# Full-depth low-order query operand for the stick-breaking scores, with SBUF slots rebalanced to make room

A Trainium2 kernel in Tile, reviewed for correctness before it was run.

## The reference

~~~python
import jax, jax.numpy as jnp
from jax import lax
import numpy as np
D_MODEL = 1024
BATCH = 1
SEQ = 1024
DEPTH = 2
MIX_WIDTH = D_MODEL
POOL_WIDTH = D_MODEL // 4
SG_WIDTH = D_MODEL // 4
SB_WIDTH = D_MODEL // 2
POOL_WINDOWS = (2, 4, 8, 16)
N_POOL_GROUPS = len(POOL_WINDOWS)
POOL_GW = POOL_WIDTH // N_POOL_GROUPS
CHUNK = 128
SG_HEADS = 4
SG_HD = SG_WIDTH // SG_HEADS
SB_HD = 64
SB_HEADS = SB_WIDTH // SB_HD
Q_BLOCK = 128
IN_COLS = POOL_WIDTH + 2 * SG_WIDTH + 3 * SB_WIDTH
D_FF = 4 * D_MODEL
EPS = 1e-6
kernel_name = "hybrid_pool_sgmlp_stickbreak_block"
def rms_norm(x, g):
    xf = x.astype(jnp.float32)
    y = xf * lax.rsqrt(jnp.mean(xf * xf, axis=-1, keepdims=True) + EPS)
    return (y * g.astype(jnp.float32)).astype(x.dtype)
def pool_mixer(h, w_grp, scale):
    B, S, _ = h.shape
    hf = h.astype(jnp.float32)
    cs = jnp.cumsum(hf, axis=1)
    t = jnp.arange(S)
    pooled = []
    for gi, w in enumerate(POOL_WINDOWS):
        c = cs[..., gi * POOL_GW:(gi + 1) * POOL_GW]
        lag = jnp.pad(c, ((0, 0), (w, 0), (0, 0)))[:, :S]
        cnt = jnp.minimum(t + 1, w).astype(jnp.float32)[None, :, None]
        pooled.append((c - lag) / cnt)
    d = (jnp.concatenate(pooled, axis=-1) - hf).astype(h.dtype)
    d = d.reshape(B, S, N_POOL_GROUPS, POOL_GW)
    y = jnp.einsum('bsgc,gcd->bsgd', d, w_grp).reshape(B, S, POOL_WIDTH)
    return y * scale
def spatial_gate(z, g_norm, w_s, b_s):
    B, S, _ = z.shape
    u, v = z[..., :SG_WIDTH], z[..., SG_WIDTH:]
    v = rms_norm(v, g_norm)
    v = v.reshape(B, S // CHUNK, CHUNK, SG_HEADS, SG_HD)
    mask = jnp.tril(jnp.ones((CHUNK, CHUNK), dtype=w_s.dtype))
    sv = jnp.einsum('hts,bnshc->bnthc', w_s * mask, v)
    sv = sv + b_s.T[None, None, :, :, None]
    return u * sv.reshape(B, S, SG_WIDTH)
def stick_breaking_attention(q, k, v):
    B, S, _ = q.shape
    nb = S // Q_BLOCK
    q = q.reshape(B, S, SB_HEADS, SB_HD).transpose(0, 2, 1, 3)
    k = k.reshape(B, S, SB_HEADS, SB_HD).transpose(0, 2, 1, 3)
    v = v.reshape(B, S, SB_HEADS, SB_HD).transpose(0, 2, 1, 3)
    qb = q.reshape(B, SB_HEADS, nb, Q_BLOCK, SB_HD).transpose(2, 0, 1, 3, 4)
    inv_sqrt_d = 1.0 / np.sqrt(SB_HD).astype(np.float32)
    tk = jnp.arange(S)
    def block(args):
        i, qi = args
        z = jnp.einsum('bhqd,bhkd->bhqk', qi, k).astype(jnp.float32) * inv_sqrt_d
        tq = i * Q_BLOCK + jnp.arange(Q_BLOCK)
        causal = (tk[None, :] < tq[:, None])[None, None]
        log_beta = jax.nn.log_sigmoid(z)
        log_1m = jnp.where(causal, jax.nn.log_sigmoid(-z), 0.0)
        after = lax.cumsum(log_1m, axis=3, reverse=True) - log_1m
        a = jnp.where(causal, jnp.exp(log_beta + after), 0.0)
        return jnp.einsum('bhqk,bhkd->bhqd', a.astype(v.dtype), v)
    out = lax.map(block, (jnp.arange(nb), qb))
    return out.transpose(1, 0, 3, 2, 4).reshape(B, S, SB_WIDTH)
def setup_inputs(seed: int = 0) -> dict:
    key = jax.random.key(seed)
    ks = jax.random.split(key, 16)
    f32 = jnp.float32
    nrm = lambda k, shape, s: jax.random.normal(k, shape, f32) * s
    return {
        "x": jax.random.normal(ks[0], (BATCH, SEQ, D_MODEL), f32),
        "norm1": 1.0 + nrm(ks[1], (DEPTH, D_MODEL), 0.02),
        "w_in": nrm(ks[2], (DEPTH, D_MODEL, IN_COLS), D_MODEL ** -0.5),
        "pool_w": nrm(ks[3], (DEPTH, N_POOL_GROUPS, POOL_GW, POOL_GW), POOL_GW ** -0.5),
        "pool_scale": 1.0 + nrm(ks[4], (DEPTH, POOL_WIDTH), 0.02),
        "sg_norm": 1.0 + nrm(ks[5], (DEPTH, SG_WIDTH), 0.02),
        "sg_w": nrm(ks[6], (DEPTH, SG_HEADS, CHUNK, CHUNK), 0.5 * CHUNK ** -0.5),
        "sg_b": 1.0 + nrm(ks[7], (DEPTH, SG_HEADS, CHUNK), 0.1),
        "w_out": nrm(ks[8], (DEPTH, MIX_WIDTH, D_MODEL), MIX_WIDTH ** -0.5),
        "norm2": 1.0 + nrm(ks[9], (DEPTH, D_MODEL), 0.02),
        "w_up": nrm(ks[10], (DEPTH, D_MODEL, D_FF), D_MODEL ** -0.5),
        "w_down": nrm(ks[11], (DEPTH, D_FF, D_MODEL), 0.5 * D_FF ** -0.5),
        "final_norm": 1.0 + nrm(ks[12], (D_MODEL,), 0.02),
    }
def reference(x, norm1, w_in, pool_w, pool_scale, sg_norm, sg_w, sg_b, w_out, norm2, w_up, w_down, final_norm):
    c1 = POOL_WIDTH
    c2 = c1 + 2 * SG_WIDTH
    c3 = c2 + SB_WIDTH
    c4 = c3 + SB_WIDTH
    for l in range(DEPTH):
        h = rms_norm(x, norm1[l])
        proj = h @ w_in[l]
        a_in, b_in = proj[..., :c1], proj[..., c1:c2]
        q, k, v = proj[..., c2:c3], proj[..., c3:c4], proj[..., c4:]
        ya = pool_mixer(a_in, pool_w[l], pool_scale[l])
        yb = spatial_gate(jax.nn.gelu(b_in), sg_norm[l], sg_w[l], sg_b[l])
        yc = stick_breaking_attention(q, k, v)
        x = x + jnp.concatenate([ya, yb, yc], axis=-1) @ w_out[l]
        h = rms_norm(x, norm2[l])
        x = x + jnp.square(jax.nn.relu(h @ w_up[l])) @ w_down[l]
    return rms_norm(x, final_norm)
_drawn_inputs = setup_inputs
def setup_inputs(seed=0):
    import zlib
    import numpy as np
    out = dict(_drawn_inputs(seed))
    spreads = {}
    factors = {'norm1': 3.154, 'pool_scale': 6.15, 'sg_norm': 8.0, 'norm2': 4.087, 'final_norm': 2.892}
    for name, (base, spread) in spreads.items():
        noise = np.random.default_rng([zlib.crc32(name.encode()), seed]).standard_normal(out[name].shape)
        drawn = base * np.exp(spread * noise) if base else spread * noise
        out[name] = __import__('jax').numpy.asarray(drawn.astype(out[name].dtype))
    for name, factor in factors.items():
        out[name] = (out[name] * factor).astype(out[name].dtype)
    return out
~~~

## The kernel before

This version passed the check below.

~~~python
from contextlib import ExitStack
import concourse.bass as bass
import concourse.tile as tile
from concourse import mybir
from concourse.masks import make_identity
F32 = mybir.dt.float32
F32R = mybir.dt.float32r
AF = mybir.ActivationFunctionType
ALU = mybir.AluOpType
PSUM = bass.MemoryType.PSUM
NOSYNC = mybir.DependencyClass.NoSync
P = 128
S = 1024
D = 1024
KT = D // P
CH = 512
NB = S // P
DEPTH = 2
NFT = 32
GRP = 4
NS = 4
NA = 8
NBIG = 4
BLK = (15, 11, 7, 3)
POOL_STEPS = 8
POOL_FROM = 22
PACED = 24
W_EARLY = 400
EVAC_EARLY = 400
TAIL = ((1, 0, 512), (0, 0, 256), (0, 256, 256))
OUT_POOL = (2, 5, 6)
EPS = 1e-6
WINDOWS = ((2, 4), (8, 16))
PADW = 16
GELU_A = 0.044715
GELU_B = 1.5957691216057308
ISQ = 0.125
C_N1 = 0
C_N2 = C_N1 + DEPTH * KT
C_NF = C_N2 + DEPTH * KT
C_PS = C_NF + KT
C_IC = C_PS + DEPTH * 2
C_END = C_IC + 2 * PADW
def trunk_kernel(tc, xT, w_in, w_out, w_up, w_down, pool_w, sgw, sgb, sgn, cst, outT):
    nc = tc.nc
    with ExitStack() as ctx:
        per = ctx.enter_context(tc.tile_pool(name="per", bufs=1))
        pps = ctx.enter_context(tc.tile_pool(name="pps", bufs=1, space=PSUM))
        ident = per.tile([P, P], F32, name="ident")
        make_identity(nc, ident)
        ones = per.tile([P, 2], F32, name="ones")
        nc.vector.memset(ones, 1.0)
        mhalf = per.tile([P, 4], F32, name="mhalf")
        nc.vector.memset(mhalf, -0.5)
        warm = per.tile([P, 2], F32, name="warm")
        nc.scalar.activation(warm, ones, AF.Sigmoid)
        cs = per.tile([P, C_END], F32, name="cs")
        nc.sync.dma_start(cs, cst)
        uid = [0]
        def nm(s):
            uid[0] += 1
            return f"{s}_{uid[0]}"
        def t512(tag, bufs, dt=F32, pool=None):
            return (pool or per).tile([P, CH], dt, tag=tag, name=nm(tag), bufs=bufs)
        def tmp():
            return t512("tmp", 4)
        def psj():
            return pps.tile([P, CH], F32, tag="pj", name=nm("pj"), bufs=2)
        misc = [None]
        def psm():
            return misc[0]()
        xh, xl, rbc, rst = {}, {}, {}, {}
        acc = {}
        def early(n):
            return tc.high_priority(offset=n)
        def split(hi, lo, src):
            nc.scalar.copy(hi, src)
            nc.vector.tensor_sub(lo, src, hi.bitcast(F32))
        def put_x(k, c, src, gain):
            g = cs[:, gain + k : gain + k + 1]
            h = t512("xh", 16, F32R)
            nc.scalar.activation(h, src, AF.Copy, scale=g)
            lo = t512("xl", 16, F32R)
            nc.vector.scalar_tensor_tensor(
                out=lo, in0=src, scalar=g, in1=h.bitcast(F32), op0=ALU.mult, op1=ALU.subtract
            )
            xh[k, c], xl[k, c] = h, lo
        def add_sq(k, c, src, two=None):
            if k == 0:
                acc[c] = []
            new = len(acc[c]) <= int(two is not None)
            if new:
                acc[c].append(t512("th", 2, F32, two) if acc[c] else t512("rbc", 3))
            a = acc[c][k % len(acc[c])]
            sq = a if new else tmp()
            if two is None or k % 2:
                nc.scalar.activation(sq, src, AF.Square)
            else:
                nc.gpsimd.tensor_mul(sq, src, src)
            if not new:
                (nc.vector if two is not None and k % 2 else nc.gpsimd).tensor_add(a, a, sq)
        def rms_col(c):
            rst[c] = inv_rms([[a[:, b * P : (b + 1) * P] for a in acc[c]] for b in range(4)])
        def inv_rms(blocks):
            ps = psm()
            n = len(blocks)
            for b, parts in enumerate(blocks):
                for i, a in enumerate(parts):
                    nc.tensor.matmul(ps[:, 2 * b : 2 * b + 2], a, ones, start=i == 0, stop=i == len(parts) - 1)
            r = per.tile([P, 4], F32, tag="rst", name=nm("rst"), bufs=4)
            nc.vector.tensor_scalar(
                out=r[:, 0:n], in0=ps[:, 0 : 2 * n].rearrange("p (b two) -> p b two", two=2)[:, :, 0],
                scalar1=1.0 / D, scalar2=EPS, op0=ALU.mult, op1=ALU.add,
            )
            nc.gpsimd.tensor_tensor(out=r[:, 0:n], in0=r[:, 0:n], in1=mhalf[:, 0:n], op=ALU.pow)
            return r
        def rms_row(c):
            rbc[c] = bcast(rst[c], 4)
        def bcast(r, n):
            pb = psm()
            for b in range(n):
                nc.tensor.matmul(pb[:, b * P : (b + 1) * P], r[:, b : b + 1].broadcast_to([P, P]), ident, start=True, stop=True)
            bc = t512("rbc", 3)
            nc.scalar.copy(bc[:, 0 : n * P], pb[:, 0 : n * P])
            return bc
        def rms(*cs_):
            for c in cs_:
                rms_col(c)
            for c in cs_:
                rms_row(c)
        def load_w(src, pool=None, tag="w", bufs=2):
            raw = per.tile([P, D], F32, tag="raw", name=nm("raw"), bufs=2)
            pool = pool or per
            h = pool.tile([P, D], F32R, tag=tag + "h", name=nm(tag + "h"), bufs=bufs)
            lo = pool.tile([P, D], F32R, tag=tag + "l", name=nm(tag + "l"), bufs=bufs)
            nc.sync.dma_start(raw, src)
            with early(W_EARLY):
                split(h, lo, raw)
            return h, lo
        pace = []
        def mm3(ps, wx, first, last):
            n = len(wx)
            for i, ((ah, al), (bh, bl)) in enumerate(wx):
                mm = nc.tensor.matmul(ps, ah, bh, start=first and i == 0, stop=False)
                if pace and first and i == 0:
                    tc.add_manual_dep(
                        mm.ins, pace.pop(), mybir.DependencyInfo(NOSYNC, mybir.DependencyReason.DATA), reason="pace"
                    )
                nc.tensor.matmul(ps, ah, bl, start=False, stop=False)
                nc.tensor.matmul(ps, al, bh, start=False, stop=last and i == n - 1)
        def proj(w, c, bank=None):
            ps = (bank or psj)()
            mm3(
                ps,
                [((w[0][:, k * P : (k + 1) * P], w[1][:, k * P : (k + 1) * P]), (xh[k, c], xl[k, c])) for k in range(KT)],
                True, True,
            )
            return ps
        def proj_tok(w2, c, o, out):
            for k in range(KT):
                xs_ = tuple(t[k, c][:, o * P : (o + 1) * P] for t in (xh, xl))
                ws_ = tuple(t[:, (k % 4) * 256 : (k % 4 + 1) * 256] for t in w2[k // 4])
                mm3(out, [(xs_, ws_)], k == 0, k == KT - 1)
        def tok_steps(w2, start, evac):
            bank = []
            def step(c, o):
                if o == 0:
                    start(c)
                if o % 2 == 0:
                    bank.append(psj())
                out = bank[-1][:, (o % 2) * 256 : (o % 2) * 256 + 256]
                proj_tok(w2, c, o, out)
                with early(EVAC_EARLY):
                    evac(c, o, out)
                if (c, o) == (0, 3):
                    prefetch()
            return [lambda c=c, o=o: step(c, o) for c in (1, 0) for o in range(4)]
        xd = ctx.enter_context(tc.tile_pool(name="xd", bufs=1, space=bass.MemoryType.DRAM))
        xres = {}
        for k in range(KT):
            for c in (1, 0):
                xres[0, k, c] = xT[k * P : (k + 1) * P, c * CH : (c + 1) * CH]
                xres[1, k, c] = xd.tile([P, CH], F32, tag=f"xd{k}{c}", name=f"xd_{k}_{c}")
        order = []
        for l in range(DEPTH):
            order += [w_in[l, i] for i in (4, 0, 12, 13, 5, 1, 6, 2, 14, 15, 7, 3, 8, 9, 16, 17, 10, 11)]
            order += [w_out[l, i] for i in (4, 5, 6, 7, 0, 1, 2, 3)]
            order += [w_up[l, i] for i in range(NFT)]
        ready = []
        def prefetch():
            if order:
                ready.append(load_w(order.pop(0)))
        def next_w(ahead=True):
            if not ready:
                prefetch()
            w = ready.pop(0)
            if ahead:
                prefetch()
            return w
        def next_two():
            return [next_w(False), next_w(False)]
        for l in range(DEPTH):
            yp = tc.tile_pool(name=f"yp{l}", bufs=1, side="right", reuse_waits="tile")
            yp_ = yp.__enter__()
            yatt, pa, xg, xu = {}, [], {}, {}
            arp = tc.tile_pool(name=f"ar{l}", bufs=1, side="right", reuse_waits="tile")
            ar = arp.__enter__()
            with (
                tc.tile_pool(name=f"at{l}", bufs=1, reuse_waits="tile") as at,
                tc.tile_pool(name=f"ap{l}", bufs=1, space=PSUM, reuse_waits="tile") as ap,
            ):
                misc[0] = lambda: ap.tile([P, CH], F32, tag="t", name=nm("t"), bufs=2)
                v2, kx, qh, ql = {}, {}, {}, {}
                HI = (slice(0, 64), slice(64, 128))
                LO = (slice(64, 128), slice(0, 64))
                def v_steps(hf):
                    w2 = []
                    def start(c):
                        if not w2:
                            w2.extend(next_two())
                        for pr in (2 * hf, 2 * hf + 1):
                            v2[pr, c] = (at if pr == 3 else ar).tile(
                                [P, 4, 2, P], F32R, tag=("v0", "v1", "v0", "v3")[pr], name=nm("v"), bufs=2
                            )
                    def evac(c, o, ps):
                        for i in range(2):
                            t = v2[2 * hf + i, c]
                            p3 = ps[:, i * P : (i + 1) * P].rearrange("p (h d) -> p h d", h=2)
                            sc = rst[c][:, o : o + 1]
                            nc.scalar.activation(t[:, o, :, 0:64], p3, AF.Copy, scale=sc)
                            nc.vector.scalar_tensor_tensor(
                                out=t[:, o, :, 64:128], in0=p3, scalar=sc,
                                in1=t[:, o, :, 0:64].bitcast(F32), op0=ALU.mult, op1=ALU.subtract,
                            )
                    return tok_steps(w2, start, evac)
                def k_evac(pr, c, ps):
                    t = tmp()
                    nc.vector.tensor_mul(t, ps, rbc[c])
                    for h in range(2):
                        kt = t512(f"kx{pr % 2}", 4, F32R, at if pr % 2 else ar)
                        nc.scalar.copy(kt[HI[h]], t[HI[h]])
                        nc.vector.tensor_sub(kt[LO[h]], t[HI[h]], kt[HI[h]].bitcast(F32))
                        kx[pr, h, c] = kt
                def q_evac(pr, c, ps):
                    t = tmp()
                    nc.vector.tensor_mul(t, ps, rbc[c])
                    qlo = t512("ql", 2, F32R, at)
                    for h in range(2):
                        qt = t512("qh", 4, F32R, at)
                        nc.scalar.copy(qt[HI[h]], t[HI[h]])
                        nc.gpsimd.tensor_scalar(
                            out=qt[LO[h]], in0=t[HI[h]], scalar1=1.0, scalar2=0.0, op0=ALU.mult, op1=ALU.add
                        )
                        nc.vector.tensor_sub(qlo[HI[h]], t[HI[h]], qt[HI[h]].bitcast(F32))
                        qh[pr, h, c] = qt
                    ql[pr, c] = qlo
                def qk_steps(pr):
                    w = []
                    def step(c, evac, new):
                        if new:
                            w.append(next_w())
                        ps = proj(w[-1], c)
                        with early(EVAC_EARLY):
                            evac(pr, c, ps)
                    return [
                        lambda c=c, evac=evac: step(c, evac, c == 1) for evac in (k_evac, q_evac) for c in (1, 0)
                    ]
                def sticks(pr, h, i):
                    c, o = divmod(i, 4)
                    qs = slice(o * P, (o + 1) * P)
                    prev, res = None, {}
                    for kc in ((0, 1) if c == 0 else (1,)):
                        lo = o * P if kc == c else 0
                        w = CH - lo
                        z = ap.tile([P, CH], F32, tag="z", name=nm("z"), bufs=3)
                        kt = kx[pr, h, kc]
                        nc.tensor.matmul(z[:, 0:w], qh[pr, h, c][:, qs], kt[:, lo:CH], start=True, stop=False)
                        mm = nc.tensor.matmul(z[:, 0:w], ql[pr, c][HI[h], qs], kt[HI[h], lo:CH], start=False, stop=True)
                        last_qk[0] = mm.ins.name
                        s = t512("s", NS, F32, at)
                        a = t512("a", NA, F32, at)
                        nc.scalar.activation(s[:, lo:CH], z[:, 0:w], AF.Sigmoid, scale=-ISQ)
                        nc.scalar.activation(a[:, lo:CH], z[:, 0:w], AF.Sigmoid, scale=ISQ)
                        if prev is None:
                            for t, fill in ((s, 1.0), (a, 0.0)):
                                nc.gpsimd.affine_select(
                                    out=t[:, lo : lo + P], in_=t[:, lo : lo + P], pattern=[[1, P]],
                                    compare_op=ALU.is_gt, fill=fill, base=0, channel_multiplier=-1,
                                )
                        else:
                            nc.gpsimd.tensor_mul(a[:, 0:1], a[:, 0:1], prev[:, CH - 1 : CH])
                        sl = s[:, lo:CH]
                        nc.vector.tensor_tensor_scan(
                            sl, sl, sl, 1.0 if prev is None else prev[:, CH - 1 : CH], ALU.mult, ALU.bypass
                        )
                        nc.gpsimd.tensor_mul(a[:, lo + 1 : CH], a[:, lo + 1 : CH], s[:, lo : CH - 1])
                        prev = s
                        res[kc] = a
                    return res
                def attend(pr, c, j, h, aw):
                    po = ap.tile([P, CH], F32, tag="av", name=nm("av"), bufs=1)
                    kbs = [2 * j + 1, 2 * j] + list(range(2 * j + 2, NB))
                    for u in range(0, len(kbs), 2):
                        pt = ap.tile([P, CH], F32, tag="t", name=nm("t"), bufs=2)
                        wd, spans = 0, []
                        for kb in kbs[u : u + 2]:
                            b0 = wd
                            for qq in range(2):
                                if kb < 2 * j + qq:
                                    continue
                                kc, ko = divmod(kb, 4)
                                nc.tensor.transpose(pt[:, wd : wd + P], aw[qq][kc][:, ko * P : (ko + 1) * P], ident)
                                wd += P
                            spans.append((kb, b0, wd))
                        th = t512("th", 2, F32R, at)
                        nc.scalar.copy(th[:, 0:wd], pt[:, 0:wd])
                        tl = t512("tl", 2, F32R, at)
                        nc.vector.tensor_sub(tl[:, 0:wd], pt[:, 0:wd], th[:, 0:wd].bitcast(F32))
                        for kb, b0, b1 in spans:
                            vv = v2[pr, kb // 4][:, kb % 4, h, :]
                            out = po[:, 0 : b1 - b0]
                            nc.tensor.matmul(out, vv, th[:, b0:b1], start=kb == kbs[0], stop=False)
                            nc.tensor.matmul(out, vv, tl[:, b0:b1], start=False, stop=kb == kbs[-1])
                    if (pr, c) not in yatt:
                        yatt[pr, c] = t512("y", 8, F32, yp_)
                    ysl = slice((j % 2) * 256, (j % 2) * 256 + 256)
                    yt = at.tile([P, 256], F32, tag="yt", name=nm("yt"), bufs=2)
                    nc.scalar.copy(yt[HI[h]], po[LO[h], 0:256])
                    nc.vector.tensor_add(yatt[pr, c][HI[h], ysl], po[HI[h], 0:256], yt[HI[h]])
                last_qk = [None]
                xs = {}
                def load_x(c, ks):
                    for k in ks:
                        xs[k, c] = t512(*(("a", NA) if len(xs) % 12 < 8 else ("s", NS)), F32, at)
                        nc.sync.dma_start(xs[k, c], xres[0, k, c])
                def use_x(c):
                    for k in range(KT):
                        put_x(k, c, xs[k, c], C_N1)
                    for k in range(KT):
                        add_sq(k, c, xs[k, c], at)
                if l == 0:
                    load_x(1, range(1))
                    prefetch()
                    load_x(1, range(1, 4))
                    prefetch()
                    load_x(1, range(4, 8))
                    use_x(1)
                    load_x(0, range(8))
                wkq = next_two()
                pkq = [ap.tile([P, CH], F32, tag="z", name=nm("z"), bufs=3) for _ in range(2)]
                for k in range(KT):
                    for w, ps in zip(wkq, pkq):
                        mm3(ps, [(tuple(t[:, k * P : (k + 1) * P] for t in w), (xh[k, 1], xl[k, 1]))], k == 0, k == KT - 1)
                if l == 0:
                    rms(1)
                    use_x(0)
                    rms(0)
                else:
                    rms(1, 0)
                k_evac(0, 1, pkq[0])
                q_evac(0, 1, pkq[1])
                units = [(pr, c, j, h) for pr in range(4) for c, j in ((1, 3), (1, 2), (0, 1), (0, 0)) for h in range(2)]
                fill = {}
                def spread(steps, lo, hi):
                    cost = [BLK[units[n][2]] for n in range(lo, hi)]
                    done, tot = 0, 0
                    for n in range(lo, hi):
                        tot += cost[n - lo]
                        upto = -(-len(steps) * tot // sum(cost))
                        fill.setdefault(n, []).extend(steps[done:upto])
                        done = upto
                vs = v_steps(0)
                def p0_step(i):
                    ps = proj(wkq[i], 0)
                    with early(EVAC_EARLY):
                        (k_evac, q_evac)[i](0, 0, ps)
                    prefetch()
                p0 = [lambda: p0_step(0), lambda: p0_step(1)]
                def pool_steps():
                    w = []
                    def step(i, c):
                        if c == 1:
                            w.append(next_w())
                            pa.append(ar.tile([P, S], F32, tag="v1", name=nm("pa"), bufs=2))
                        ps = proj(w[-1], c)
                        with early(EVAC_EARLY):
                            nc.vector.tensor_mul(pa[i][:, c * CH : (c + 1) * CH], ps, rbc[c])
                    return [lambda i=i, c=c: step(i, c) for i in range(2) for c in (1, 0)]
                def gate_v_steps():
                    w2 = []
                    def start(c):
                        if not w2:
                            w2.extend(next_two())
                        for hf in range(2):
                            xg[c, hf] = t512("kx0", 4, F32, ar)
                    def evac(c, o, ps):
                        nc.scalar.activation(
                            xg[c, o // 2][:, (o % 2) * 256 : (o % 2) * 256 + 256], ps, AF.Copy,
                            scale=rst[c][:, o : o + 1],
                        )
                    return tok_steps(w2, start, evac)
                def gate_u_steps():
                    w, t = [], []
                    def step(pr, c):
                        if c == 1:
                            w.append(next_w())
                            t.append(ar.tile([P, S], F32, tag="v0", name=nm("xu"), bufs=2))
                        xu[pr, c] = t[pr][:, c * CH : (c + 1) * CH]
                        ps = proj(w[-1], c)
                        with early(EVAC_EARLY):
                            nc.vector.tensor_mul(xu[pr, c], ps, rbc[c])
                    return [lambda pr=pr, c=c: step(pr, c) for pr in range(2) for c in (1, 0)]
                fill[0] = p0 + vs[0:4]
                fill[2] = vs[4:6]
                fill[3] = vs[6:8]
                spread(qk_steps(1), 4, 8)
                spread(qk_steps(2), 8, 16)
                vs = v_steps(1)
                fill[15] += vs[0:2]
                fill[16] = vs[2:4]
                spread(vs[4:8], 17, 20)
                spread(qk_steps(3), 19, 24)
                rest = pool_steps() + gate_v_steps() + gate_u_steps()
                spread(rest[0:POOL_STEPS], POOL_FROM, 32)
                pend = None
                for n, (pr, c, j, h) in enumerate(units):
                    aw = [sticks(pr, h, 2 * j + e) for e in range(2)]
                    if pend is not None:
                        attend(*pend)
                    for f in fill.get(n, ()):
                        if n >= PACED:
                            pace[:] = [last_qk[0]]
                        f()
                        pace.clear()
                    pend = (pr, c, j, h, aw)
                attend(*pend)
                for f in rest[POOL_STEPS:]:
                    f()
            pop = tc.tile_pool(name=f"po{l}", bufs=1, space=PSUM, reuse_waits="tile")
            pop_ = pop.__enter__()
            def pso():
                return pop_.tile([P, CH], F32, tag="po", name=nm("po"), bufs=4)
            def psg():
                return pop_.tile([P, CH], F32, tag="pg", name=nm("pg"), bufs=2)
            misc[0] = psg
            yq = tc.tile_pool(name=f"yq{l}", bufs=1, side="right", reuse_waits="tile")
            yq_ = yq.__enter__()
            yh, yl = {}, {}
            def split_y(half):
                for k in range(4):
                    for c in (1, 0):
                        if half == 1:
                            src = yatt[k, c]
                        elif k < 2:
                            src = pa[k][:, c * CH : (c + 1) * CH]
                        else:
                            src = xu[k - 2, c]
                        h, lo = t512("yh", 8, F32R, yq_), t512("yl", 8, F32R, yq_)
                        split(h, lo, src)
                        yh[4 * half + k, c], yl[4 * half + k, c] = h, lo
            def out_proj(half, evac):
                for mp in range(4):
                    w = next_w()
                    for me in range(2):
                        m = 2 * mp + me
                        for c in (1, 0):
                            ps = pso()
                            mm3(
                                ps,
                                [
                                    (
                                        tuple(t[:, (me * 4 + k) * P : (me * 4 + k + 1) * P] for t in w),
                                        (yh[4 * half + k, c], yl[4 * half + k, c]),
                                    )
                                    for k in range(4)
                                ],
                                True, True,
                            )
                            evac(m, c, ps)
            x1 = {}
            def first(m, c, ps):
                xr = tmp()
                nc.sync.dma_start(xr, xres[l, m, c])
                x1[m, c] = t512("xh", 16)
                nc.vector.tensor_add(x1[m, c], ps, xr)
            with tc.tile_pool(name=f"mx{l}", bufs=1, reuse_waits="tile") as mx:
                def big(dt=F32):
                    return mx.tile([P, S], dt, tag="big", name=nm("big"), bufs=NBIG)
                pw = tmp()[:, 0:256].rearrange("p (i d) -> p i d", i=2)
                nc.gpsimd.memset(pw, 0.0)
                for g in range(4):
                    r = slice((g % 2) * 64, (g % 2) * 64 + 64)
                    nc.sync.dma_start(pw[r, g // 2, r], pool_w[l, g])
                pwh = mx.tile([P, 2, P], F32R, name="pwh")
                nc.scalar.copy(pwh, pw)
                pwl = mx.tile([P, 2, P], F32R, name="pwl")
                nc.vector.tensor_sub(pwl, pw, pwh.bitcast(F32))
                for i in range(2):
                    a = pa[i]
                    cur, wdw = a, 1
                    sums = {}
                    while wdw < WINDOWS[i][1]:
                        rows = slice(64, 128) if 2 * wdw == WINDOWS[i][1] else slice(0, 128)
                        nx = big()
                        ln = S - wdw
                        nc.gpsimd.tensor_add(nx[rows, 0:ln], cur[rows, 0:ln], cur[rows, wdw:S])
                        nc.vector.tensor_copy(nx[rows, ln:S], cur[rows, ln:S])
                        cur = nx
                        wdw *= 2
                        sums[wdw] = cur
                    E0 = S - PADW
                    for e in range(2):
                        rows = slice(64 * e, 64 * e + 64)
                        win = WINDOWS[i][e]
                        sm = sums[win]
                        ic = cs[rows, C_IC + i * PADW : C_IC + (i + 1) * PADW]
                        nc.vector.tensor_mul(sm[rows, E0:S], sm[rows, E0:S], ic)
                        nc.vector.tensor_sub(a[rows, E0:S], sm[rows, E0:S], a[rows, E0:S])
                        nc.vector.scalar_tensor_tensor(
                            out=a[rows, 0:E0], in0=sm[rows, 0:E0], scalar=1.0 / win, in1=a[rows, 0:E0],
                            op0=ALU.mult, op1=ALU.subtract,
                        )
                    dh = big(F32R)
                    nc.scalar.copy(dh, a)
                    dl = big(F32R)
                    nc.vector.tensor_sub(dl, a, dh.bitcast(F32))
                    psc = cs[:, C_PS + 2 * l + i : C_PS + 2 * l + i + 1]
                    for c in (1, 0):
                        csl = slice(c * CH, (c + 1) * CH)
                        ps = psg()
                        mm3(ps, [((pwh[:, i, :], pwl[:, i, :]), (dh[:, csl], dl[:, csl]))], True, True)
                        nc.scalar.activation(a[:, csl], ps, AF.Copy, scale=psc)
                sw = tmp().rearrange("p (h t) -> p h t", h=4)
                nc.sync.dma_start(sw, sgw[l])
                nc.gpsimd.affine_select(
                    out=sw, in_=sw, pattern=[[0, 4], [-1, P]], compare_op=ALU.is_ge, fill=0.0,
                    base=0, channel_multiplier=1,
                )
                swh = mx.tile([P, 4, P], F32R, name="swh")
                nc.scalar.copy(swh, sw)
                swl = mx.tile([P, 4, P], F32R, name="swl")
                nc.vector.tensor_sub(swl, sw, swh.bitcast(F32))
                sb = mx.tile([P, 2, P], F32, name="sb")
                nc.sync.dma_start(sb, sgb[l])
                gn = mx.tile([P, 256], F32, name="gn")
                nc.sync.dma_start(gn, sgn[l].partition_broadcast(P))
                def gelu(dst, src, t):
                    nc.gpsimd.tensor_mul(t, src, src)
                    nc.gpsimd.tensor_scalar(out=t, in0=t, scalar1=GELU_A, scalar2=1.0, op0=ALU.mult, op1=ALU.add)
                    nc.gpsimd.tensor_mul(t, t, src)
                    nc.scalar.activation(t, t, AF.Sigmoid, scale=GELU_B)
                    nc.vector.tensor_mul(dst, src, t)
                for c in (1, 0):
                    t = big()
                    ss = mx.tile([P, 4], F32, tag="ss", name=nm("ss"), bufs=2)
                    for hf in range(2):
                        x = xg[c, hf]
                        th = t[:, hf * CH : (hf + 1) * CH]
                        gelu(x, x, th)
                        for o in range(2):
                            sl = slice(o * 256, (o + 1) * 256)
                            nc.scalar.activation(
                                th[:, sl], x[:, sl], AF.Square, accum_out=ss[:, 2 * hf + o : 2 * hf + o + 1]
                            )
                    nc.vector.tensor_scalar(out=ss, in0=ss, scalar1=1.0 / 256, scalar2=EPS, op0=ALU.mult, op1=ALU.add)
                    nc.gpsimd.tensor_tensor(out=ss, in0=ss, in1=mhalf, op=ALU.pow)
                    vh, vl = big(F32R), big(F32R)
                    for hf in range(2):
                        x = xg[c, hf]
                        for o in range(2):
                            sl = slice(o * 256, (o + 1) * 256)
                            nc.vector.scalar_tensor_tensor(
                                out=x[:, sl], in0=x[:, sl], scalar=ss[:, 2 * hf + o : 2 * hf + o + 1], in1=gn,
                                op0=ALU.mult, op1=ALU.mult,
                            )
                        split(vh[:, hf * CH : (hf + 1) * CH], vl[:, hf * CH : (hf + 1) * CH], x)
                    for pr in range(2):
                        u = xu[pr, c]
                        gelu(u, u, t512("gt", 3, F32, mx))
                        g = t512("gt", 3, F32, mx)
                        for b2 in range(2):
                            ps = psg()
                            for e in range(2):
                                o = 2 * b2 + e
                                vs = slice(o * 256 + pr * P, o * 256 + pr * P + P)
                                rhs = tuple(
                                    w_[:, 2 * pr : 2 * pr + 2, :].rearrange("p h t -> p (h t)") for w_ in (swh, swl)
                                )
                                mm3(ps[:, 256 * e : 256 * e + 256], [((vh[:, vs], vl[:, vs]), rhs)], True, True)
                            p4 = ps.rearrange("p (b h t) -> p b h t", b=2, h=2)
                            for h in range(2):
                                rows = slice(64 * h, 64 * h + 64)
                                nc.vector.tensor_add(
                                    g[rows, 256 * b2 : 256 * b2 + 256].rearrange("p (b t) -> p b t", b=2),
                                    p4[rows, :, h, :],
                                    sb[rows, pr, :].unsqueeze(1).broadcast_to([64, 2, P]),
                                )
                        nc.gpsimd.tensor_mul(u, u, g)
                split_y(1)
                out_proj(1, first)
            xap = tc.tile_pool(name=f"xa{l}", bufs=1, reuse_waits="tile")
            xap_ = xap.__enter__()
            xa = {}
            def second(m, c, ps):
                xa[m, c] = t512("xa", 16, F32, xap_)
                nc.vector.tensor_add(xa[m, c], ps, x1[m, c])
                put_x(m, c, xa[m, c], C_N2 + l * KT)
                add_sq(m, c, xa[m, c])
            split_y(0)
            out_proj(0, second)
            yq.__exit__(None, None, None)
            arp.__exit__(None, None, None)
            yp.__exit__(None, None, None)
            misc[0] = psg
            def finish(c, t, n, parts):
                nb = n // P
                bc = bcast(inv_rms([[a[:, b * P : (b + 1) * P] for a in parts] for b in range(nb)]), nb)[:, 0:n]
                per_dma = CH // n
                for k0 in range(0, KT, per_dma):
                    o = t512("xh", 16)
                    for e in range(per_dma):
                        k = k0 + e
                        x = xa[k, c][:, t : t + n]
                        oe = o[:, e * n : (e + 1) * n]
                        g = cs[:, C_NF + k : C_NF + k + 1]
                        if k % 8 in OUT_POOL:
                            nc.gpsimd.tensor_scalar(out=oe, in0=x, scalar1=g, scalar2=0.0, op0=ALU.mult, op1=ALU.add)
                            nc.gpsimd.tensor_mul(oe, oe, bc)
                        else:
                            nc.vector.scalar_tensor_tensor(out=oe, in0=x, scalar=g, in1=bc, op0=ALU.mult, op1=ALU.mult)
                    dst = outT[k0 * P : (k0 + per_dma) * P, c * CH + t : c * CH + t + n]
                    (nc.sync, nc.scalar)[k0 // per_dma % 2].dma_start(
                        dst.rearrange("(k p) t -> p k t", p=P), o.rearrange("p (k t) -> p k t", k=per_dma)
                    )
            with tc.tile_pool(name=f"ml{l}", bufs=1, reuse_waits="tile") as ml:
                rms(1, 0)
                for g in range(NFT // GRP):
                    last = g == NFT // GRP - 1
                    ah, al = {}, {}
                    for f in range(GRP):
                        w = next_w()
                        for c in (1, 0):
                            ps = proj(w, c, pso if (g, f) == (0, 1) else None)
                            r = tmp()
                            nc.vector.scalar_tensor_tensor(
                                out=r, in0=ps, scalar=0.0, in1=rbc[c], op0=ALU.max, op1=ALU.mult
                            )
                            h = t512("ah", 8, F32R, ml)
                            nc.scalar.activation(h, r, AF.Square)
                            nc.gpsimd.tensor_mul(r, r, r)
                            lo = t512("al", 8, F32R, ml)
                            nc.vector.tensor_sub(lo, r, h.bitcast(F32))
                            ah[f, c], al[f, c] = h, lo
                    wd = [load_w(w_down[l, g * GRP + f], ml, "d", 4) for f in range(GRP)]
                    if last and l == DEPTH - 1:
                        mcs = [(m, c, t, n) for c, t, n in TAIL for m in range(KT)]
                    else:
                        mcs = [(m, c, 0, CH) for m in range(KT) for c in (1, 0)]
                    for m, c, t, n in mcs:
                        ps = pso()[:, 0:n]
                        msl = slice(m * P, (m + 1) * P)
                        ts = slice(t, t + n)
                        mm3(
                            ps,
                            [((wd[f][0][:, msl], wd[f][1][:, msl]), (ah[f, c][:, ts], al[f, c][:, ts])) for f in range(GRP)],
                            True, True,
                        )
                        x = xa[m, c][:, ts]
                        nc.vector.tensor_add(x, ps, x)
                        if last and l < DEPTH - 1:
                            put_x(m, c, x, C_N1 + (l + 1) * KT)
                            nc.sync.dma_start(xres[l + 1, m, c], x)
                            add_sq(m, c, x)
                        elif last:
                            sq = t512("xl", 16, F32)[:, 0:n]
                            nc.scalar.activation(sq, x, AF.Square)
                            if m == 0:
                                sums = sq
                            elif m < KT - 1:
                                nc.gpsimd.tensor_add(sums, sums, sq)
                            else:
                                finish(c, t, n, (sums, sq))
            xap.__exit__(None, None, None)
            pop.__exit__(None, None, None)
def _layout(i):
    import numpy as np
    f = lambda a: np.ascontiguousarray(a)
    x = i["x"]
    w_in = i["w_in"]
    L = w_in.shape[0]
    def mtiles(w):
        r, c = w.shape[1:]
        return w.reshape(L, r // P, P, c // P, P).transpose(0, 3, 2, 1, 4).reshape(L, c // P, P, r)
    def vtiles(w):
        c = w.shape[2]
        return w.reshape(L, 2, 4, P, c // 256, 256).transpose(0, 4, 1, 3, 2, 5).reshape(L, c // 128, P, 1024)
    out = {}
    out["xT"] = f(x[0, ::-1].T)
    out["w_in"] = f(np.concatenate([
        mtiles(w_in[:, :, 768:1280]),
        mtiles(w_in[:, :, 1280:1792]),
        mtiles(w_in[:, :, 0:256]),
        mtiles(w_in[:, :, 256:512]),
        vtiles(w_in[:, :, 1792:2304]),
        vtiles(w_in[:, :, 512:768]),
    ], axis=1))
    wo = i["w_out"].reshape(L, 2, 4, P, 4, 2, P)
    out["w_out"] = f(wo.transpose(0, 1, 4, 3, 5, 2, 6).reshape(L, 8, P, 1024))
    out["w_up"] = f(mtiles(i["w_up"]))
    out["w_down"] = f(i["w_down"].reshape(L, NFT, P, D))
    out["pool_w"] = f(i["pool_w"])
    out["sgw"] = f(i["sg_w"][:, :, ::-1, ::-1].transpose(0, 3, 1, 2))
    sgb = i["sg_b"][:, :, ::-1].reshape(L, 2, 2, 1, P)
    out["sgb"] = f(np.broadcast_to(sgb, (L, 2, 2, 64, P)).transpose(0, 2, 3, 1, 4).reshape(L, P, 2, P))
    out["sgn"] = f(i["sg_norm"])
    col = lambda a: a.reshape(-1, P).T
    ic = np.empty((P, 2, PADW), np.float32)
    t = np.arange(PADW)[::-1] + 1
    for a in range(2):
        for e in range(2):
            ic[64 * e : 64 * e + 64, a] = 1.0 / np.minimum(t, WINDOWS[a][e])
    out["cst"] = f(np.concatenate([
        col(i["norm1"]), col(i["norm2"]), col(i["final_norm"]), col(i["pool_scale"]), ic.reshape(P, -1),
    ], axis=1))
    return out
def kernel(**inputs):
    import numpy as np
    import concourse.bacc as bacc
    from concourse.bass_utils import run_bass_kernel_spmd
    arrs = _layout({k: np.asarray(v) for k, v in inputs.items()})
    nc = bacc.Bacc("TRN2", target_bir_lowering=False, num_devices=1)
    arrays, args = {}, []
    for name, a in arrs.items():
        arrays[f"in_{name}"] = a
        args.append(nc.dram_tensor(f"in_{name}", a.shape, mybir.dt.from_np(a.dtype), kind="ExternalInput").ap())
    args.append(nc.dram_tensor("out_T", (D, S), F32, kind="ExternalOutput").ap())
    with tile.TileContext(nc, schedule_with_timeline_sim=True) as tc:
        trunk_kernel(tc, *args)
    r = run_bass_kernel_spmd(nc, [arrays], core_ids=[0])
    return r.results[0]["out_T"].T[::-1][None].copy()
~~~

## The change

The second score matmul, which adds the low-order part of q, now contracts over all 128 partitions like the first. Each head gets its own `ql` tile, holding the residual in its own half and zeros in the other, so both matmuls read whole `qh`, `ql` and `kt` tiles. To pay for the extra tiles, the `rbc` tag shrinks from three buffers to two. The layer-0 sum-of-squares accumulators move into the attention pool's `tl` and `th` slots, which are idle at that point.

~~~diff
--- before.py
+++ after.py
@@ -89,9 +89,9 @@
             if k == 0:
                 acc[c] = []
             new = len(acc[c]) <= int(two is not None)
             if new:
-                acc[c].append(t512("th", 2, F32, two) if acc[c] else t512("rbc", 3))
+                acc[c].append(t512("rbc", 2) if two is None else t512("th" if acc[c] else "tl", 2, F32, two))
             a = acc[c][k % len(acc[c])]
             sq = a if new else tmp()
             if two is None or k % 2:
                 nc.scalar.activation(sq, src, AF.Square)
@@ -119,9 +119,9 @@
         def bcast(r, n):
             pb = psm()
             for b in range(n):
                 nc.tensor.matmul(pb[:, b * P : (b + 1) * P], r[:, b : b + 1].broadcast_to([P, P]), ident, start=True, stop=True)
-            bc = t512("rbc", 3)
+            bc = t512("rbc", 2)
             nc.scalar.copy(bc[:, 0 : n * P], pb[:, 0 : n * P])
             return bc
         def rms(*cs_):
             for c in cs_:
@@ -243,18 +243,18 @@
                         kx[pr, h, c] = kt
                 def q_evac(pr, c, ps):
                     t = tmp()
                     nc.vector.tensor_mul(t, ps, rbc[c])
-                    qlo = t512("ql", 2, F32R, at)
                     for h in range(2):
                         qt = t512("qh", 4, F32R, at)
                         nc.scalar.copy(qt[HI[h]], t[HI[h]])
                         nc.gpsimd.tensor_scalar(
                             out=qt[LO[h]], in0=t[HI[h]], scalar1=1.0, scalar2=0.0, op0=ALU.mult, op1=ALU.add
                         )
+                        qlo = t512(f"ql{h}", 2, F32R, at)
+                        nc.gpsimd.memset(qlo[LO[h]].bitcast(F32), 0.0)
                         nc.vector.tensor_sub(qlo[HI[h]], t[HI[h]], qt[HI[h]].bitcast(F32))
-                        qh[pr, h, c] = qt
-                    ql[pr, c] = qlo
+                        qh[pr, h, c], ql[pr, h, c] = qt, qlo
                 def qk_steps(pr):
                     w = []
                     def step(c, evac, new):
                         if new:
@@ -274,9 +274,9 @@
                         w = CH - lo
                         z = ap.tile([P, CH], F32, tag="z", name=nm("z"), bufs=3)
                         kt = kx[pr, h, kc]
                         nc.tensor.matmul(z[:, 0:w], qh[pr, h, c][:, qs], kt[:, lo:CH], start=True, stop=False)
-                        mm = nc.tensor.matmul(z[:, 0:w], ql[pr, c][HI[h], qs], kt[HI[h], lo:CH], start=False, stop=True)
+                        mm = nc.tensor.matmul(z[:, 0:w], ql[pr, h, c][:, qs], kt[:, lo:CH], start=False, stop=True)
                         last_qk[0] = mm.ins.name
                         s = t512("s", NS, F32, at)
                         a = t512("a", NA, F32, at)
                         nc.scalar.activation(s[:, lo:CH], z[:, 0:w], AF.Sigmoid, scale=-ISQ)
~~~

## The check

The check is the build for the chip, then a run in the instruction-level simulator with its race detector on. The run must end, and the outputs must be finite and agree with the reference within bounds. The ways it can end:

A. it passes
B. a data race: two accesses to the same memory (SBUF, PSUM or DRAM) that nothing orders, a PSUM bank conflict among them
C. a semaphore race: a wait that different increments can meet, or an increment or clear that is not ordered with a wait and can change what the wait sees
D. deadlock or hang: instructions wait on each other for ever, whether the build finds the cycle, the simulator stops, or the run times out
E. NaN or inf turns up in an output or on the way
F. wrong values: finite, but they differ from the reference by more than the check allows
G. a read of memory that was never written or still holds another tile's data, or an access out of bounds
H. the build refuses the kernel: no space, an operand or instruction that the hardware rules do not allow, or a check of the builder such as low-precision accumulation
I. the chip stops the program with an error

## The review, before the run

**SBUF space.** Per partition, `per` falls to 100 KiB plus about 1 KiB of small tiles: tmp 8, rbc 4, xh 32, xl 32, raw 8, wh 8, wl 8. The `at` pool grows from 62 to 66 KiB: v3 8, kx1 8, qh 8, ql0 4, ql1 4, s 8, a 16, th 4, tl 4, yt 2. The right side holds `ar` 24 and `yp` 16. The attention peak is therefore 206 KiB plus small tiles.

The earlier version already reached that figure during `second`: per 102, xa 32, yq 32, ar 24, yp 16. It built, so this fits. In the new version the `second` phase falls to 204 KiB. PSUM is unchanged at 2 + 2 + 3 + 1 = 8 banks.

**`rbc` with two slots.** The tiles in code order, per layer:
- Layer 0 attention holds `rbc[1]` and `rbc[0]`. Their last readers are the pool and gate-u steps in `rest`.
- `second` opens `acc[1]` and `acc[0]` in the same two slots, after those readers.
- `rms(1, 0)` runs both `rms_col` calls before either `rms_row`. Each broadcast tile therefore replaces an accumulator whose matmul readers come earlier in the code.
- In the last MLP group all four up-projections read `rbc` before the down-projection's `add_sq` or `finish` asks for a slot.
- The three `finish` calls need one slot each in turn, and each call's readers precede the reuse.

No `rbc` reader follows the tile that displaces it, so there is no slot cycle.

**Accumulators in `tl`/`th`.** Layer 0 uses two tiles of each tag, one per `c`. `rms_col` reads them before the first `attend` allocates either tag. For `two=at`, k=0 selects `tl` and k=1 selects `th`, and `k % len(acc[c])` picks the right one afterwards. Layer 1 never calls `use_x`. The F32/F32R mix within a tag already existed for `th`.

**`ql0`/`ql1` lifetimes.** Each tag gets two tiles per pair, c=1 then c=0, as `q_evac` runs. `spread(qk_steps(2), 8, 16)` places its steps at n=8, 11, 13 and 14. The c=0 `q_evac` for pair 2 thus falls at n=14, while pair 1's h=1, c=0 tile is still read by `sticks` at n=15.

The new `ql1` tile must wait for those later matmuls. They do not depend on pair 2's query, so the wait is not circular. `qh` already had the same pattern in the passing version. The memset has no data input and may run early, but only once its slot is free.

**Initialisation and values.** `qlo[LO[h]]` is zeroed across all 512 columns and `qlo[HI[h]]` receives the residual, so all 128 rows are written. `kt` holds k-high in `HI[h]` and k-low in `LO[h]`. The product is q-low·k-high + 0·k-low, equal to the old half-depth product. `k_evac` writes both halves of `kt`, and its values are finite.

**Ordering.** GpSimd writes one half of `qlo`, VectorE the other, and TensorE reads both. They are accesses to one tile, so Tile orders the matmul after both writers. `tensor_sub` takes its two SBUF inputs from the same start partition. The start/stop pair on `z` is intact, and `last_qk` still names the second matmul.

**Least trusted place.** `nc.gpsimd.memset(qlo[LO[h]].bitcast(F32), 0.0)` is the only write of an F32R tile through an F32 view. Every other `bitcast(F32)` here is a read, and every other F32R operand is written as F32R. The sizes match and zero is exact in both formats, so the numbers are safe. What remains is whether a build check on matmul operand producers objects to the unrounded writer. No line of the kernel settles that.

Chances: A 66%, B 2%, C 1%, D 5%, E 1%, F 3%, G 2%, H 19%, I 1%.

Forecast: A

## The result

The version passed the check. It also gave the right result on a Trainium2 chip.

## An earlier try

An earlier version of this change deadlocked:

~~~text
DeadlockException: Deadlock detected!
Tile z_429_2012 (needed by I-2013, InstMatmult from kernel.py::279) is waiting for a slot of tag 'z' of pool 'ap0' (bufs=3); all of that tag's slots are held by z_420_1976, z_423_1989, z_426_1999.
Tile qh_419_1972 (needed by I-1973, InstTensorCopy from kernel.py::253) is waiting for a slot of tag 'qh' of pool 'at0' (bufs=4); all of that tag's slots are held by qh_273_1351, qh_391_1845, qh_392_1849, qh_418_1968.
Tile kx1_546_2683 (needed by I-2684, InstTensorCopy from kernel.py::245) is waiting for a slot of tag 'kx1' of pool 'at0' (bufs=4); all of that tag's slots are held by kx1_185_965, kx1_213_1087, kx1_522_2575, kx1_523_2578.
Tile pa_605_2913 (needed by I-2939, InstTensorTensor from kernel.py::389) is waiting for a slot of tag 'v1' of pool 'ar0' (bufs=2); all of that tag's slots are held by v_112_477, v_139_678.
Tile pj_634_3067 (needed by I-3068, InstMatmult from kernel.py::144) is waiting for a slot of tag 'pj' of pool 'pps' (bufs=2); all of that tag's slots are held by pj_606_2914, pj_607_2940.
[cut]
~~~

From that version to this one:

~~~diff
--- before.py
+++ after.py
@@ -90,7 +90,7 @@
                 acc[c] = []
             new = len(acc[c]) <= int(two is not None)
             if new:
-                acc[c].append(t512("th", 2, F32, two) if acc[c] else t512("rbc", 2))
+                acc[c].append(t512("rbc", 2) if two is None else t512("th" if acc[c] else "tl", 2, F32, two))
             a = acc[c][k % len(acc[c])]
             sq = a if new else tmp()
             if two is None or k % 2:
@@ -213,10 +213,6 @@
                 v2, kx, qh, ql = {}, {}, {}, {}
                 HI = (slice(0, 64), slice(64, 128))
                 LO = (slice(64, 128), slice(0, 64))
-                for h in range(2):
-                    for c in (1, 0):
-                        ql[h, c] = at.tile([P, CH], F32R, name=nm("ql"))
-                        nc.gpsimd.memset(ql[h, c][LO[h]].bitcast(F32), 0.0)
                 def v_steps(hf):
                     w2 = []
                     def start(c):
@@ -254,8 +250,10 @@
                         nc.gpsimd.tensor_scalar(
                             out=qt[LO[h]], in0=t[HI[h]], scalar1=1.0, scalar2=0.0, op0=ALU.mult, op1=ALU.add
                         )
-                        nc.vector.tensor_sub(ql[h, c][HI[h]], t[HI[h]], qt[HI[h]].bitcast(F32))
-                        qh[pr, h, c] = qt
+                        qlo = t512(f"ql{h}", 2, F32R, at)
+                        nc.gpsimd.memset(qlo[LO[h]].bitcast(F32), 0.0)
+                        nc.vector.tensor_sub(qlo[HI[h]], t[HI[h]], qt[HI[h]].bitcast(F32))
+                        qh[pr, h, c], ql[pr, h, c] = qt, qlo
                 def qk_steps(pr):
                     w = []
                     def step(c, evac, new):
@@ -277,7 +275,7 @@
                         z = ap.tile([P, CH], F32, tag="z", name=nm("z"), bufs=3)
                         kt = kx[pr, h, kc]
                         nc.tensor.matmul(z[:, 0:w], qh[pr, h, c][:, qs], kt[:, lo:CH], start=True, stop=False)
-                        mm = nc.tensor.matmul(z[:, 0:w], ql[h, c][:, qs], kt[:, lo:CH], start=False, stop=True)
+                        mm = nc.tensor.matmul(z[:, 0:w], ql[pr, h, c][:, qs], kt[:, lo:CH], start=False, stop=True)
                         last_qk[0] = mm.ins.name
                         s = t512("s", NS, F32, at)
                         a = t512("a", NA, F32, at)
~~~

## Which parts matter

Each of these was run through the same check:

- the change without its part at lines 93 to 93 (from `acc[c].append(t512("th", 2, F32, two) if acc[c] else t512("rbc", 3))`) of the kernel before: was refused by the build ("AssertionError: In a pool, same tags must have the same bufs, align_bytes and offset, but bufs 2 != 3 or align_bytes 32 != 32 or offset None != None for rbc /   line 130, in rms: rms_row(c) /   line 118, in rms_row: rbc[c] = bcast(rst[c], 4)")

## Why

**The per-pair `ql` tile decides it.** For pair 2, `spread(qk_steps(2), 8, 16)` has block costs 3, 3, 7, 7, 11, 11, 15, 15. Its four steps fall at n=8, 11, 13 and 14. The c=0 `q_evac` of pair 2 therefore stands in the code after unit 14's `sticks` and before unit 15's. Unit 15 is pair 1, c=0, h=1, so it still needs pair 1's query.

In the version that passed, the residual is a new tile, `qlo = t512(f"ql{h}", 2, F32R, at)`, stored as `ql[pr, h, c]`. Unit 15 reads the tile written at n=7, where pair 1's c=0 `q_evac` falls. The new `ql1` tile waits for that reader, and the reader waits for nothing of pair 2.

**The earlier try shows the slip.** It kept one `ql[h, c]` tile for all pairs and overwrote it in place. The tile names can be counted:
- qh_391 and qh_392 come from one `q_evac`.
- Unit 14's `sticks` then uses 12 names and `attend` of unit 13 uses 11. One `pj` and one `tmp` follow, which leads to qh_418 and qh_419.
- z_420, z_423, z_426 and z_429 are spaced by three, which is one c=0 unit of four score tiles: unit 15.
- qh_273, the odd holder, is the h=1 tile of the preceding `q_evac`, pair 1, c=0.

In code order, qh_419's copy comes first and unit 15 follows. The copy waits for a `qh` slot, and qh_273 frees one only after all of unit 15's first score matmuls. The last of those needs z_429, and all `z` slots are held by z_420, z_423 and z_426.

Each of those holders needs its second matmul, which read `ql[1, 0]`. That tile's latest write in code order is the `tensor_sub` of the n=14 `q_evac`, which reads qh_419. The cycle is closed.

The in-place tile was also wrong in value, since unit 15 would have taken pair 2's residual for pair 1's scores. More `z` slots might have turned the deadlock into wrong numbers (not run). The `kx1`, `pa` and `pj` waiters in the message come later in the code and are most likely consequences; the text is cut.

**Zeros.** `nc.gpsimd.memset(qlo[LO[h]].bitcast(F32), 0.0)` fills the half that now meets k-low in `kt`. The product gains only zero terms. Without the memset, the full-depth matmul would read unwritten or stale rows (not run). The pass shows that the build takes this F32 view of an F32R matmul operand.

**`rbc` with two slots.** The run with the old line 93 was refused because "bufs 2 != 3": every request for the tag must name the same count. With two slots, `rms` reads each accumulator in `rms_col` before the `rms_row` that needs its slot. The accumulators in `second` come after the last `rbc` reader in `rest`.

**Not settled.** No run isolates moving the first layer-0 accumulator from `rbc` to `tl`. By reading, two `rbc` slots would serve that order as well, because `rms(1)` precedes `use_x(0)`. Its use may be overlap only (not run).

## On a chip

The chip run gave the right result, so whether this F32R operand, zeroed through an F32 view, works on the silicon is answered for that run. A simulator pass alone would have left that open, and nothing shown says how closely the simulator models F32R arithmetic. It also says nothing of speed: neither run's time is shown.

## The review in hindsight

The forecast was right. The deciding step was the `ql0`/`ql1` paragraph. It placed pair 2's c=0 `q_evac` at n=14, found pair 1's h=1, c=0 tile still read at n=15, and concluded "They do not depend on pair 2's query, so the wait is not circular." That is the place where the earlier try deadlocked.

The paragraph stated that independence without giving its ground. It did not say that the `pr` in the key `ql[pr, h, c]`, together with a new tile at each `q_evac`, is what makes the statement true, nor that one tile per head and column block would have failed there.

The largest doubt, 19% for H, rested on the F32 view of the F32R tile in the `memset`. The review correctly said that no line of the kernel settled it, and the pass did.

On `rbc`, the review traced the two slots through `second`, `rms(1, 0)` and `finish`, and the pass agrees. It did not write out layer 0's own order of `rms(1)`, `use_x(0)`, `rms(0)`, where the accumulators no longer use that tag.

## What to carry to other kernels

When an operand is prepared ahead of use in a software-pipelined loop, find the exact trip where the next round's write stands before the previous round's last read. A tile overwritten in place there makes the old reader depend on the new writer; if the new writer also waits, directly or through other tags, for a slot that is freed only after that reader has run, the build deadlocks, and otherwise the reader takes the new round's values. Give each round its own rotating tile, and check that the wait for its slot ends in readers that need nothing from the new round. When the buffer count of a tag changes, change it at every request, because the build refuses a mismatch.
